# A change to a kernel

A Trainium2 kernel in raw Bass. Each change is traced through the code before it is run; then its result is given, and at the end why.

## The inputs

From the reference program:

~~~python
D_MODEL = 1024
BATCH = 1
SEQ = 256
DEPTH = 2
PLE_DIM = 256
N_HEADS = 16
HEAD_DIM = 64
ATT_DIM = N_HEADS * HEAD_DIM
NSA_KV_HEADS = 4
NSA_KV_DIM = NSA_KV_HEADS * HEAD_DIM
CMP_BLOCK = 32
CMP_STRIDE = 16
CMP_HIDDEN = 256
SEL_BLOCK = 64
SEL_TOPN = 16
WINDOW = 512
NSA_Q_BLOCK = 64
NSA_PROJ = ATT_DIM + 6 * NSA_KV_DIM + 3 * N_HEADS
MOBA_KV_HEADS = 4
MOBA_KV_DIM = MOBA_KV_HEADS * HEAD_DIM
MOBA_BLOCK = 256
MOBA_TOPK = 3
MOBA_Q_BLOCK = 16
N_GROUPS = 4
EXPERTS_PER_GROUP = 8
N_EXPERTS = N_GROUPS * EXPERTS_PER_GROUP
TOPK_IN_GROUP = 2
D_EXPERT = 128
NORM_EPS = 1e-6
FORCED_SCORE = 1e9
DEPTH_2 = 1
D_MIX = D_MODEL
D_POOL = D_MIX // 2
D_ATTN = D_MIX - D_POOL
POOL_WINDOWS = (2, 4, 8, 16)
N_POOL_GROUPS = len(POOL_WINDOWS)
POOL_GROUP_DIM = D_POOL // N_POOL_GROUPS
N_HEADS_2 = D_ATTN // HEAD_DIM
DILATION_PAIRS = ((128, 1), (512, 4), (2048, 16))
Q_BLOCK = 128
D_PROJ_IN = D_POOL + 3 * D_ATTN
D_FF = 2816
N_MOD = 9
EPS = 1e-6
_drawn_inputs = setup_inputs
def setup_inputs(seed=0):
    out = dict(first_inputs(seed))
    for name, value in second_inputs(seed + 1).items():
        if name != "x":
            out[name + "_2"] = value
    return out
def setup_inputs(seed=0):
    import zlib
    import numpy as np
    out = dict(_drawn_inputs(seed))
    spreads = {}
    factors = {'ln_ple': 2.721,
     'a_ck_pos': 4.009,
     'k_norm_shared': 3.111,
     'b_q_norm': 2.934,
     'moe_b_expert': 3.181,
     'b_ada_2': 4.014,
     'g_ffn1_2': 8.0,
     'g_mix_2': 6.733,
     'pool_scale_2': 8.0,
     'g_ffn2_2': 8.0}
    for name, (base, spread) in spreads.items():
        noise = np.random.default_rng([zlib.crc32(name.encode()), seed]).standard_normal(out[name].shape)
        drawn = base * np.exp(spread * noise) if base else spread * noise
        out[name] = jnp.asarray(drawn.astype(out[name].dtype))
    for name, factor in factors.items():
        out[name] = (out[name] * factor).astype(out[name].dtype)
    return out
~~~

## The kernel

This version passes the check below. Parts that the changes do not touch are left out, as marked.

~~~python
import collections
from contextlib import ExitStack
import numpy as np
import concourse.bass as bass
from concourse import mybir
ALU = mybir.AluOpType
ACT = mybir.ActivationFunctionType
F32 = mybir.dt.float32
F32R = mybir.dt.float32r
AX = mybir.AxisListType.X
P = 128
D = 1024
TT = 2
CH = 2048
RING = 6
NSEM = 8
WBUF = 3
# ... lines 18 to 23 left out
    at = 0
# ... lines 25 to 37 left out
    def up(self, name, *labels, by=1):
        self.count[name] += by
        for label in labels:
            self.value[label] = (self.handles[name], self.count[name])
        return self.handles[name]
    def restart(self):
        self.count, self.dry = {n: 0 for n in self.handles}, False
    def at(self, *label):
        if self.dry:
            return self.value.get(label, (self.handles["full"], 1))
        return self.value[label]
# ... lines 49 to 56 left out
def w_cols(w, c0, n):
    v = w.reshape(P, 8, -1)
    return [("split", v[:, 4 * i:4 * i + 4, c0:c0 + n]) for i in range(2)]
# ... lines 60 to 62 left out
def pairs_plan(n, gu, down, extra):
# ... lines 64 to 77 stand in the diff
def plan_stream(w):
    plan = []
    w_in = w["a_w_in"][0]
    def ada(stage, j):
        v = w["w_ada_2"][0].reshape(P, 8, -1)
        return [("ada", v[:, 2 * (q % 4):2 * (q % 4) + 2, 1024 * (q // 4):1024 * (q // 4) + 1024]) for q in ada_quarters(stage, j)]
    def compress(name):
        v = w[name][0].reshape(16, P, 256).transpose(1, 0, 2)
        return [("raw", v[:, 8 * i:8 * i + 8, :]) for i in range(2)]
    def rows(v):
        return [("split", v.reshape(2, P, D).transpose(1, 0, 2))]
    def experts(l):
# ... lines 90 to 97 left out
        def step(i, *cs):
            return [load(i, c) for c in cs]
        order = [("split", ("expert", l, c), store if c == 0 else None) for c in (0, 1, 2)] + step(0, 0, 1)
        for i in range(len(STEPS)):
# ... lines 102 to 110 stand in the diff
        if l == 1:
# ... lines 112 to 118 stand in the diff
        plan += experts(l)
        plan += rows(w["ple_w_proj"][l])
        for c in (0, 512):
            plan += w_cols(w["ple_w_gate"][l], c, 512)
    def ffn(i):
        g, u = (w[f"w{i}_{k}_2"][0].reshape(P, 8, -1) for k in ("gate", "up"))
        def gu(j):
            n = slice(256 * j, 256 * j + 256)
            return [("split", side_by_side(g[:, 4 * k:4 * k + 4, n], u[:, 4 * k:4 * k + 4, n])) for k in range(2)]
        def down(j):
            return rows(w[f"w{i}_down_2"][0][256 * j:256 * j + 256])
# ... lines 130 to 136 stand in the diff
    chunks, loads, first = [], [], {}
    for entry in plan:
# ... lines 139 to 149 left out
def program(nc, d, out, plan, first_chunk):
    with ExitStack() as ctx:
        def sb(name, shape, dt=F32):
            return ctx.enter_context(nc.sbuf_tensor(name, shape, dt))
        def ap(t, at, n, parts=P):
            return t[0:parts, at:at + n]
        ring = sb("ring", [P, RING, CH])
# ... lines 157 to 166 left out
        AR = sb("AR", [P, 11008])
# ... lines 168 to 171 left out
        S = sb("S", [P, 640])
# ... lines 173 to 183 left out
        split_no, splits_before, ada_no = {}, [], []
# ... lines 185 to 194 left out
        up, at = G.up, G.at
# ... lines 196 to 204 left out
        def half(hf):
            return slice(512 * hf, 512 * hf + 512)
# ... lines 207 to 215 left out
        KV = two(ap(AR, 5888, 3072))
# ... lines 217 to 236 left out
        def q_of(h, first=0):
            return (XL if h % 2 else XH)[:, first + h // 2, :]
# ... lines 239 to 247 left out
        moba_pairs = [[(h, KV[:, :, 256 + 64 * (h // 4):320 + 64 * (h // 4)]) for h in (2 * j, 2 * j + 1)] for j in range(8)]
# ... lines 249 to 255 stand in the diff
        YH, YL = KL[:, 0:1024], KL[:, 1024:2048]
        R = ap(AR, 6144, 1600)
        PL = ap(AR, 7744, 512)
        BR = AR[0:1, 6144:7168]
        GTB = two(ap(AR, 7168, 2048))
        GF = ap(AR, 9216, 1024)
        SC8 = S[:, 576:584]
# ... lines 263 to 269 left out
        RV, at_ = {}, 0
        for name, n in (("L", 36), ("mg", 1), ("sg", 1), ("gx", 4), ("og", 4), ("g_eq", 4), ("g_t", 4), ("g_m", 1), ("sel", 32), ("x", 8),
# ... lines 272 to 275 left out
            RV[name], at_ = v[:, :, 0] if n == 1 else v, at_ + 2 * n
        OFF = R[:, 1000:1004].rearrange("p (a n) -> p a n", a=2)
# ... lines 278 to 287 stand in the diff
            freed_by, turn_, held, chunk = {}, collections.Counter(), set(), [0]
            def bank(*key, by, hold=False, of=tuple(range(8))):
# ... lines 290 to 366 left out
            def out_project(stage, x, part=None):
                for hf in range(2):
                    project((stage, hf), x, lambda t: [("hps", stage, t, hf)])
                    if part is not None and hf == 0:
                        ada_sum(part)
# ... lines 372 to 456 left out
            def ada_sums(stage, j):
                for part in ada_due[stage, j]:
                    ada_sum(part)
            def gated(name, n, view, l):
# ... lines 461 to 467 left out
                        o = ps("gu", name, j, t)[:, :].rearrange("p (b n) -> p b n", b=hv(0).shape[1])
# ... lines 469 to 478 left out
                def turn_hidden(j):
                    b = bank("tn", name, j, by=[("htl", name, j)])
                    for t in range(TT):
                        e.wait_ge(*at("hid", name, j, t))
                    for x in range(2):
                        for t in range(TT):
                            ins = e.transpose(b[:, 256 * x + 128 * t:256 * x + 128 * t + 128], HID[:, j % 2, t, tok(x)], ID)
                    ins.then_inc(up("full", ("tn", name, j)))
# ... lines 487 to 505 left out
                for j in range(n):
# ... lines 507 to 516 left out
                    if j == 0:
                        for t in range(TT):
# ... lines 519 to 526 stand in the diff
            def experts(l):
                name = f"moe{l}"
                def gate_up_all(i, between=None):
# ... lines 530 to 534 left out
                    for t in range(TT):
                        o = ps("gu", name, 0, t)[:, :].rearrange("p (b n) -> p b n", b=4)
# ... lines 537 to 540 left out
                        labels = [("gu", name, 0, t)] if i else []
# ... lines 542 to 555 left out
                def gather():
                    e.wait_ge(*at("ga", l))
                    for k in range(8):
                        b = bank("ga", l, k, by=[("xs3", l, k)])
# ... lines 560 to 566 stand in the diff
                            ins = e.matmul(b[:, 41 * x:41 * x + 41], GA[:, t, 128 * x:128 * x + 128], RV["cwr"][:, t, :], start=x + t == 0, stop=x + t == 3)
# ... lines 568 to 574 stand in the diff
                def turn_all():
                    b = bank("tn", name, 0, by=[("htl", name, 0)])
# ... lines 577 to 602 left out
                    o = ps("gu", name, s)[:, :].rearrange("p (b n) -> p b n", b=4)
# ... lines 604 to 612 left out
                def turn_hidden(s):
                    b = bank("tn", name, s, by=[("htl", name, s)], of=(6, 7))
                    e.wait_ge(*at("hid", name, s))
                    for u in range(2):
                        ins = e.transpose(b[:, tok(u)], HID[:, s % 2, 0, tok(u)], ID)
                    ins.then_inc(up("full", ("tn", name, s)))
# ... lines 619 to 651 left out
# ... lines 652 to 660 stand in the diff
# ... lines 661 to 695 left out
            def nsa():
# ... lines 697 to 731 left out
                for j in range(2):
# ... lines 733 to 738 stand in the diff
# ... lines 739 to 747 left out
                def compressed(hf):
                    b = bank("cs", hf, by=[("cs", hf)], of=(4, 5))
                    e.wait_ge(*at("kb"))
                    e.wait_ge(*at("lo", ("qt", hf), 6))
                    for t in range(TT):
                        for j in range(8):
                            ins = e.matmul(b[:, 240 * t + 30 * j:240 * t + 30 * j + 30], q_of(8 * hf + j)[:, tok(t)],
                                           KB[:, 2 * hf + j // 4, :, :].rearrange("p a n -> p (a n)"), start=True, stop=True)
                    ins.then_inc(up("full", ("cs_full", hf)))
                def turn_compressed(hf):
                    b = bank("pct", hf, by=[("pct", hf)], of=(4, 5))
                    e.wait_ge(*at("pc", hf))
                    for t in range(TT):
                        ins = e.transpose(b[0:120, tok(t)], CS[:, t, 8 * hf:8 * hf + 8, :].rearrange("p h n -> p (h n)"), ID)
                    ins.then_inc(up("full", ("pct_full", hf)))
# ... lines 763 to 788 left out
            def mixer(stage):
# ... lines 790 to 800 left out
                for c in (2, 1, 0):
# ... lines 802 to 808 stand in the diff
# ... lines 809 to 822 left out
                attention("mixer", mix_pairs, keys, 4, ready, {0: pool_rest})
# ... lines 824 to 860 stand in the diff
                for n in ns:
                    k = split_no[n]
                    e.wait_ge(*at("land", n))
                    if k >= WBUF:
                        e.wait_ge(*at("used", k - WBUF))
                    e.activation(wh[:, k % WBUF, :], ring[:, n % RING, :], ACT.Copy, scale=1.0).then_inc(up("whi", ("whi", k)))
            def take(times=1, ahead=AHEAD):
                for _ in range(times):
                    split(chunks.due(ahead))
# ... lines 870 to 895 left out
            def high(name, n, dst, gain, both=False):
                for j in range(0, n, 2):
                    src = two(ps("th", name, j)[0:64, :])
                    e.wait_ge(*at("th", name, j))
                    for u in range(2):
                        ins = e.activation(dst(j + u)[0:64, :], src[:, u, :], ACT.Copy, scale=gain)
                        if both:
                            ins = e.activation(dst(j + u)[64:128, :], src[:, u, :], ACT.Copy, scale=gain)
                    ins.then_inc(up("act", ("hi", name, j)))
# ... lines 905 to 915 stand in the diff
# ... lines 916 to 931 left out
                    if i >= 3:
                        h = pairs[i - 3][1][0]
                        if h % 2:
                            j = h // 2
                            e.wait_ge(*at("o", name, j))
                            e.activation(XH[:, jo + j, :], ps("o", name, j)[:, 0:256], ACT.Copy, scale=1.0).then_inc(up("xraw", ("xh", name, j)))
            def ada_sums(stage, j):
                for part in ada_due[stage, j]:
                    if part % 3 == 2:
                        for hf in range(2):
# ... lines 942 to 950 stand in the diff
                        if j:
                            e.wait_ge(*at("hid", name, j - 1, t))
                        e.wait_ge(*at("gu", name, j, t))
                        e.activation(SG[t], ps("gu", name, j, t)[:, 0:256], ACT.Silu, scale=1.0).then_inc(up("act", ("sg", name, j, t)))
                def turn_hidden(j):
                    if j >= 2:
                        e.wait_ge(*at("down", name, j - 2))
                    e.wait_ge(*at("tn", name, j))
                    e.activation(HT[:, j % 2, 0, :], ps("tn", name, j)[:, :], ACT.Copy, scale=1.0).then_inc(up("act", ("hth", name, j)))
                take(2)
                hidden(0)
                for j in range(n):
                    if j + 1 < n:
                        take()
                        turn_hidden(j)
                        take()
# ... lines 967 to 981 stand in the diff
                split(chunks.one())
                rms(f"moe{l}", h_labels(stage))
                experts(l)
            def experts(l):
                name = f"moe{l}"
                gain = col(f"ffn{l}", 0, 8)
                def turn_hidden(s):
                    if s >= 2:
                        e.wait_ge(*at("down", name, s - 2))
                    e.wait_ge(*at("tn", name, s))
                    n = 256 if s else 512
                    e.activation(HT[:, s % 2, 0, 0:n], ps("tn", name, s)[:, 0:n], ACT.Copy, scale=1.0).then_inc(up("act", ("hth", name, s)))
# ... lines 994 to 1001 left out
                    e.activation(SG[s % 2], ps("gu", name, s)[:, 0:256], ACT.Silu, scale=CWS[:, x, 40:41]).then_inc(up("act", ("sg", name, s)))
# ... lines 1003 to 1015 left out
                for t in range(TT):
                    e.wait_ge(*at("gu", name, 0, t))
                    e.activation(SG[t], ps("gu", name, 0, t)[:, 0:256], ACT.Silu, scale=rs(t)).then_inc(up("act", ("sg", name, 0, t)))
                for k in range(8):
                    e.wait_ge(*at("gax", l, k))
# ... lines 1021 to 1031 stand in the diff
                hidden(1)
# ... lines 1033 to 1055 left out
            def nsa():
# ... lines 1057 to 1106 left out
                def weigh(hf):
                    v = CS[:, :, 8 * hf:8 * hf + 8, :]
                    e.wait_ge(*at("csub", hf))
                    for t in range(TT):
# ... lines 1111 to 1117 stand in the diff
                take(2)
                e.wait_ge(*at("rs", "kv"))
# ... lines 1120 to 1125 left out
                for c in range(2):
# ... lines 1127 to 1133 left out
                    if c == 0:
                        high("skt", 4, lambda j: KS[0][:, j, :], col("ks")[0:64, :], True)
                        root(qss[:, :, 0:8], "bqss", 0, 1).then_inc(up("act", ("broot", 0)))
# ... lines 1137 to 1143 stand in the diff
                def z_part(c):
                    take(2)
# ... lines 1146 to 1153 stand in the diff
                    e.wait_ge(*at("pm_full", g))
# ... lines 1155 to 1190 left out
            feature_major("ffn2", MT[:, 40:48], MT[:, 32:40], free=[("mod", 6), ("mod", 7)])
# ... lines 1192 to 1198 stand in the diff
                    h = wh[:, k % WBUF, :]
                    e.wait_ge(*at("whi", k))
                    e.tensor_tensor(wl[:, k % WBUF, :], ring[:, n % RING, :], h.bitcast(F32), ALU.subtract).then_inc(up("wlo", ("wlo", k)))
            def take(times=1, ahead=AHEAD):
                for _ in range(times):
                    split(chunks.due(ahead))
# ... lines 1205 to 1238 left out
            def out_project(stage, gate=None, parts=(), part=None):
                for hf in range(2):
                    take(2)
                    for t in range(TT):
                        add_to_h(stage, t, hf, ps("pj", (stage, hf), t), ("pj", (stage, hf), t), gate, parts)
                    if part is not None and hf == 0:
                        ada_turned(part)
# ... lines 1246 to 1267 left out
            def q_norm(name, root, c):
                v = qss[:, :, 8 * c:8 * c + 8]
                inverse(v, root, c).then_inc(up("dve", (name, "inv", c)))
                e.wait_ge(*at(name, "inv", c))
# ... lines 1272 to 1278 stand in the diff
                    e.wait_ge(*at("xh", name, j))
                    e.tensor_tensor(XL[:, jo + j, :], ps("o", name, j)[:, 0:256], XH[:, jo + j, :].bitcast(F32),
                                    ALU.subtract).then_inc(up("xsplit", ("xs", name, jo + j)))
                for i in range(n + 3):
# ... lines 1283 to 1290 left out
                    if 1 <= i <= n:
                        m = i - 1
                        _, sm, fa = stat(m)
# ... lines 1294 to 1303 left out
                    if 2 <= i < n + 2:
                        m = i - 2
                        if m >= 2:
# ... lines 1307 to 1315 stand in the diff
                        h = pairs[i - 3][1][0]
# ... lines 1317 to 1319 left out
            def ada_turned(part):
# ... lines 1321 to 1324 left out
                    e.tensor_reduce(dst[:, 4 * hf:4 * hf + 4], ps("ada", part, hf)[:, :].rearrange("p (a n) -> p a n", a=4), AX,
                                    ALU.add).then_inc(up("dve", ("turnsum", part, hf)))
# ... lines 1327 to 1332 left out
            def ada_sums(stage, j):
# ... lines 1334 to 1384 stand in the diff
                e.tensor_tensor(eq, x, mx.unsqueeze(2).broadcast_to([P, 2, n]), ALU.is_equal).then_inc(up("dve", ("eq", l, names)))
                e.wait_ge(*at("eq", l, names))
                e.scalar_tensor_tensor(out=t1, in0=eq, scalar=-100.0, in1=iota[:, 0:n].unsqueeze(1).broadcast_to([P, 2, n]), op0=ALU.mult,
                                       op1=ALU.add).then_inc(up("dve", ("t1", l, names)))
# ... lines 1389 to 1392 left out
            def tiles(l):
                rk, q, qs, c, tot, na, w = RK, RV["q"], RV["qs"], RV["c"][:, 0, :], RV["tot"][:, 0, :], RV["na"][:, 0, :], RV["w"]
                n0, n1 = (rk[:, 8:12].rearrange("p (a n) -> p a n", a=2)[:, :, i] for i in range(2))
                pairs = q.rearrange("p t (a n) -> p t a n", a=2)
# ... lines 1397 to 1406 left out
                e.wait_ge(*at(*then(e.tensor_reduce(qs[:, :, 0:2], pairs, AX, ALU.add), "qs", l)))
# ... lines 1408 to 1474 left out
            def gated(name, n, l):
                def hidden(j):
                    for t in range(TT):
                        b, dst = ps("gu", name, j, t), HID[:, j % 2, t, :]
# ... lines 1479 to 1483 left out
                def turn_hidden(j):
                    e.wait_ge(*at("hth", name, j))
                    e.tensor_tensor(HT[:, j % 2, 1, :], ps("tn", name, j)[:, :], HT[:, j % 2, 0, :].bitcast(F32),
                                    ALU.subtract).then_inc(up("dve", ("htl", name, j)))
                take(2)
# ... lines 1489 to 1509 stand in the diff
                take()
# ... lines 1511 to 1513 left out
            def experts(l):
# ... lines 1515 to 1525 left out
                    weighted(HID[:, s % 2, 0, :], ps("gu", name, s), SG[s % 2], CWS[:, STEPS[s - 1][0], 2 * s:2 * s + 2]).then_inc(up("dve", ("hid", name, s)))
                def turn_hidden(s):
                    n = 256 if s else 512
                    e.wait_ge(*at("hth", name, s))
                    e.tensor_tensor(HT[:, s % 2, 1, 0:n], ps("tn", name, s)[:, 0:n], HT[:, s % 2, 0, 0:n].bitcast(F32),
                                    ALU.subtract).then_inc(up("dve", ("htl", name, s)))
# ... lines 1532 to 1543 left out
                for t in range(TT):
                    e.wait_ge(*at("sg", name, 0, t))
                    weighted(HID[:, 0, t, :], ps("gu", name, 0, t), SG[t], cwr[:, t, 0:2]).then_inc(up("dve", ("hid", name, 0, t)))
                for k in range(8):
                    e.wait_ge(*at("xh3", l, k))
                    e.scalar_tensor_tensor(out=XSL[:, k, :], in0=ps("ga", l, k)[:, 0:384], scalar=gain[:, k:k + 1], in1=XSH[:, k, :].bitcast(F32),
                                           op0=ALU.mult, op1=ALU.subtract).then_inc(up("xsplit", ("xs3", l, k)))
# ... lines 1551 to 1559 stand in the diff
                hidden(1)
# ... lines 1561 to 1577 left out
            def ple(l):
# ... lines 1579 to 1582 left out
                for hf in range(2):
                    take(2)
                    for t in range(TT):
# ... lines 1586 to 1590 left out
                        e.tensor_tensor(dst, dst, tmp, ALU.add).then_inc(up("hnew", ("h", name, t, hf)))
            def nsa():
                feature_major("mix0")
                take()
                split(chunks.one())
# ... lines 1596 to 1601 stand in the diff
                            e.tensor_reduce(ss[:, t, 4 * c - 4:4 * c], heads(SQ[:, t, 256 * c - 256:256 * c]), AX, ALU.add).then_inc(up("dve", ("kvss", c, t)))
                def blocks(i):
# ... lines 1604 to 1610 left out
                    for g in range(4):
                        base = KK[i][:, g, :]
                        src = bass.AP(base.tensor, base.offset, [list(base.ap[0]), [2, 16], [16, 15]])
                        ins = e.tensor_tensor(BL[i][:, :, 15 * g:15 * g + 15], src, pos.unsqueeze(2).broadcast_to([P, 16, 15]), ALU.add)
# ... lines 1615 to 1620 stand in the diff
# ... lines 1621 to 1645 left out
# ... lines 1646 to 1651 stand in the diff
# ... lines 1652 to 1685 left out
                def normalise(hf):
                    v, m = parts(hf)
                    e.wait_ge(*at("cexp", hf))
                    e.wait_ge(*at(*then(e.tensor_reduce(m, v, AX, ALU.add), "csum", hf)))
                    e.wait_ge(*at(*then(e.tensor_scalar(m, m, 1e-30, None, ALU.max), "csum2", hf)))
                    e.wait_ge(*at(*then(e.reciprocal(m, m), "cinv", hf)))
                    e.wait_ge(*at(*then(e.tensor_tensor(m, m, GT[:, :, 24 * hf:24 * hf + 24:3], ALU.mult), "cgate", hf)))
                    for t in range(TT):
                        ins = e.tensor_tensor(v[:, t, :, :], v[:, t, :, :], m[:, t, :].unsqueeze(2).broadcast_to([P, 8, 15]), ALU.mult)
                    ins.then_inc(up("dve", ("pc", hf)))
                def turn_compressed(hf):
                    e.wait_ge(*at("pct_full", hf))
# ... lines 1698 to 1704 stand in the diff
                take(2)
                for t in range(TT):
                    e.wait_ge(*at("skvsq", t))
                    e.tensor_reduce(ss2[:, t, 0:4], heads(SQ[:, t, 0:256]), AX, ALU.add).then_inc(up("dve", ("skvss", t)))
# ... lines 1709 to 1714 left out
                for c in range(2):
                    take(2)
                    for t in range(TT):
                        e.wait_ge(*at("bqsq", c, t))
                        e.tensor_reduce(qss[:, t, 8 * c:8 * c + 8], heads(SQ[:, t, :]), AX, ALU.add).then_inc(up("dve", ("bqss", c, t)))
# ... lines 1720 to 1722 left out
# ... lines 1723 to 1729 stand in the diff
                feature_major("mix2")
                def pool_split(g):
# ... lines 1732 to 1734 left out
                    e.tensor_tensor(XL[:, g, :], pooled(g), XH[:, g, :].bitcast(F32), ALU.subtract).then_inc(up("xsplit", ("xs", "mixer", g)))
                def pool_rest():
                    pool_split(2)
# ... lines 1738 to 1747 stand in the diff
# ... lines 1748 to 1757 left out
            e.tensor_copy(KR[:, 0:280], AR[:, 128:408]).then_inc(up("dve", ("fixed",)))
# ... lines 1759 to 1769 stand in the diff
            diagonals("ffn1")
            feature_major("ffn1")
# ... lines 1772 to 1778 stand in the diff
            gated("ffn2", 11, "ffn2")
# ... lines 1780 to 1788 left out
        def gpsimd_program(e):
            def add_to_h(stage, hf):
                dst = H[:, 0, half(hf)]
                e.wait_ge(*at("hps", stage, 0, hf))
                e.tensor_tensor(dst, dst, XN[:, 0, half(hf)], ALU.add).then_inc(up("hpool", ("h", stage, 0, hf)))
# ... lines 1794 to 1799 stand in the diff
# ... lines 1800 to 1819 left out
            wait_h("o1")
            p_rows(1)
            wait_h("ple1")
# ... lines 1823 to 1830 stand in the diff
            e.dma_start(XNF[:, 0:1536], d["ag"]).then_inc(up("ag", ("ag",), by=16), 16)
            for hf in range(2):
                add_to_h("o2", hf)
# ... lines 1834 to 1839 stand in the diff
# ... lines 1840 to 1889 left out
    mult = (dist >= 0) * ((dist <= 128) * 1.0 + (dist % 4 == 0) + (dist % 16 == 0))
# ... lines 1891 to 1908 left out
    before = np.triu(np.ones((P, P), np.float32), 1)
# ... lines 1910 to 1936 left out
    chunks, plan, first_chunk = plan_stream(inp)
# ... lines 1938 to 1955 left out
~~~

## The check

Each version is built for the chip and then run in the instruction-level simulator with its race detector on. The run must end, and the outputs must be finite and agree with the reference within bounds. A version can fail by a data race, a semaphore race, a deadlock, NaN or inf, wrong values, a read of memory that it has not written, or a refusal by the build. The simulator fills memory that was never written with NaN and refuses most reads of bytes that still belong to an earlier tile. The race detector takes semaphore waits and drains, with what follows from them, as order. Queue order serves between TensorE's matmuls and transposes, except in the row-tile case below; on another engine it does not order a compute instruction's write after an earlier compute instruction's read, whatever the distance. It also counts as data races, when nothing orders them, two engines on one PSUM bank and 32-partition quadrant, reads included; two matmuls from different row tiles of one tiling mode into one bank and quadrant; and two Pool instructions in which different Q7 cores both read or both write the same 16 partitions, the cores being counted from each operand's start partition. A wait on an engine's compute instruction covers its earlier compute instructions. Most reads of SBUF or PSUM bytes last written under another tensor's name are refused, padding included.

## Change 1, to the kernel above

~~~diff
--- before.py
+++ after.py
@@ -64,14 +64,14 @@
     plan = gu(0)
     for j in range(n):
         more = extra(j)
-        plan += (gu(j + 1) if j + 1 < n else []) + more[:-1] + down(j) + more[-1:]
+        step = gu(j + 1) if j + 1 < n else []
+        plan += step[:1] + more[:1] + step[1:] + more[1:] + down(j)
     return plan
-ADA = {"nsa": (0,), "moba": (1,), "ffn1": (2, 3, 4, 5, 6), "mixer": (7,), "ffn2": (8,)}
-ADA_STEPS = {"nsa": (0, 1), "moba": (0, 1), "ffn1": (1, 9), "mixer": (1, 2), "ffn2": (1, 6)}
+ADA = {"kv": (0,), "nsa": (1,), "ffn1": (2, 3, 4, 5, 6), "mixer": (7,), "ffn2": (8,)}
+ADA_STEP = {"kv": 1, "nsa": 4, "ffn1": 2, "mixer": 1, "ffn2": 1}
 def ada_quarters(stage, j):
-    n, (start, steps) = 4 * len(ADA[stage]), ADA_STEPS[stage]
-    i = j - start
-    return [4 * ADA[stage][q // 4] + q % 4 for q in range(min(n, n * i // steps), min(n, n * (i + 1) // steps))] if i >= 0 else []
+    n, each = 4 * len(ADA[stage]), ADA_STEP[stage]
+    return [4 * ADA[stage][q // 4] + q % 4 for q in range(min(n, each * j), min(n, each * j + each))]
 STEPS = [(0, j) for j in range(1, 8)] + [(1, j) for j in range(8, 16)] + [(2, i) for i in range(4)]
 def side_by_side(*parts):
     return np.stack([v.reshape(P, -1) for v in parts], axis=1)
@@ -102,9 +102,9 @@
             order += (step(i + 1, 0, 1) if i + 1 < len(STEPS) else []) + step(i, 2)
         return order
     plan += [("raw", w_in.reshape(P, 8, -1)[:, :, 2560:2608])]
-    for c in (1024, 1536, 2048):
-        plan += w_cols(w_in, c, 512)
-    plan += compress("a_ck_w1") + w_cols(w_in, 0, 512) + compress("a_cv_w1") + w_cols(w_in, 512, 512) + ada("nsa", 0)
+    for i, c in enumerate((1024, 1536, 2048)):
+        plan += w_cols(w_in, c, 512) + ada("kv", i)
+    plan += compress("a_ck_w1") + w_cols(w_in, 0, 512) + ada("kv", 3) + compress("a_cv_w1") + w_cols(w_in, 512, 512) + ada("nsa", 0)
     for c in (0, 512):
         plan += w_rows(w["a_w_out"][0], c)
     for l in range(2):
@@ -112,7 +112,6 @@
             plan += w_cols(w["w_kv_shared"], 0, 512)
             for c in (0, 512):
                 plan += w_cols(w["b_w_q"][0], c, 512)
-            plan += ada("moba", 0)
             for c in (0, 512):
                 plan += w_rows(w["b_w_out"][0], c)
         plan += [("raw", np.concatenate([w["moe_w_group"][l].reshape(P, 8, 4), w["moe_w_expert"][l].reshape(P, 8, 32)], axis=2))]
@@ -130,7 +129,7 @@
         return pairs_plan(11, gu, down, lambda j: ada(f"ffn{i}", j))
     plan += ffn(1)
     for i, c in enumerate((1024, 512, 0, 1536)):
-        plan += w_cols(w["w_in_2"][0], c, 512) + (ada("mixer", i) if i < 3 else [])
+        plan += w_cols(w["w_in_2"][0], c, 512) + ada("mixer", i)
     for c in (0, 512):
         plan += w_rows(w["w_out_2"][0], c)
     plan += ffn(2)
@@ -249,7 +248,7 @@
         mix_pairs = [[(h, Z[:, :, 1536 + 64 * h:1600 + 64 * h]) for h in (2 * j, 2 * j + 1)] for j in range(4)]
         SG = [ap(AR, 256 * i, 256) for i in range(2)]
         HID = ap(AR, 512, 1024).rearrange("p (j a n) -> p j a n", j=2, a=2)
-        ACC = [ap(AR, at_, 1024) for at_ in (9984, 9984, 1536, 2560, 1536, 2560, 1536, 1536, 2560)]
+        ACC = [ap(AR, at_, 1024) for at_ in (9984, 9984, 1536, 2560, 1536, 2560, 1536, 9216, 2560)]
         XSH, XSL = (v[:, :].rearrange("p (t n) -> p t n", t=8) for v in (XHT, XLT))
         GA = two(ap(AR, 8256, 768))
         GT3 = TT_[:, :].rearrange("p (a n) -> p a n", a=3)
@@ -278,10 +277,11 @@
         RK = R[:, 1004:1016]
         GS = R[:, 1016:1017]
         CWS = R[:, 1024:1147].rearrange("p (a n) -> p a n", a=3)
-        ada_due, part_order = {}, (0, 1, 2, 3, 4, 5, 6, 7, 8)
+        REUSED = {1: 0, 4: 2, 5: 3, 6: 4, 8: 5}
+        ada_due, part_order = {}, [p for stage in ADA for p in ADA[stage]]
         for stage in ("ffn1", "ffn2"):
             for j in range(12):
-                ada_due[stage, j] = [q // 4 for i in ((j - 1,) if j < 10 else () if j == 10 else (9, 10)) for q in ada_quarters(stage, i) if q % 4 == 3]
+                ada_due[stage, j] = [q // 4 for q in ada_quarters(stage, j - 1) if q % 4 == 3] if j else []
         def h_labels(stage):
             return [("h", stage, t, hf) for t in range(TT) for hf in range(2)]
         def tensor_program(e):
@@ -519,8 +519,6 @@
                             for hf in range(2):
                                 bank("y", name, t, hf, by=[("hps", name, t, hf)], hold=True)
                     down(j)
-                if l is not None:
-                    ada_sums(l, n)
                 for t in range(TT):
                     for hf in range(2):
                         let_go("y", name, t, hf)
@@ -560,7 +558,7 @@
                         e.matmul(b[:, 0:384], H[:, 0, k:D:8], GA[:, 0, :], start=True, stop=False)
                         e.matmul(b[:, 0:384], H[:, 1, k:D:8], GA[:, 1, :], start=False, stop=True).then_inc(up("full", ("gax", l, k)))
                 def gather_weights():
-                    b = bank("cws", l, by=[("cws", l)])
+                    b = bank("cws", l, by=[("cws", l)], of=(4, 5))
                     e.wait_ge(*at("cwr", l))
                     for x in range(3):
                         for t in range(TT):
@@ -568,7 +566,7 @@
                     ins.then_inc(up("full", ("cwx", l)))
                 def turn_gather():
                     for t in range(TT):
-                        b = bank("gt", l, t, by=[("gt", l, t)])
+                        b = bank("gt", l, t, by=[("gt", l, t)], of=(6, 7))
                         for x in range(3):
                             ins = e.transpose(b[:, tok(x)], GA[:, t, 128 * x:128 * x + 128], ID)
                         ins.then_inc(up("full", ("gtx", l, t)))
@@ -652,9 +650,9 @@
                 narrow_rows(name, 36, [("logits", l)])
                 gate_up_all(1, ranks)
                 gather()
-                turn_gather()
                 turn_all()
                 gather_weights()
+                turn_gather()
                 down_all()
                 gate_up(1, 0)
                 gate_up(1, 1)
@@ -733,6 +731,7 @@
                     ins = e.matmul(b[0:60, 0:64], HTS[0][:, j, :], w2[:, j, :], start=j == 0, stop=j == 1)
                 ins.then_inc(up("full", ("kc",)))
                 project("q1", "mix0", lambda t: [("qsq", 1, t)])
+                ada_sum(0)
                 turn_heads(("qt", 0), QN[:, :, 0:512], 8, [("qn", 0)])
                 b = bank("kct", by=[("kb",)], of=(6, 7))
                 e.wait_ge(*at("kcn"))
@@ -802,7 +801,7 @@
                     project_z(c)
                 turn_heads("zk", Z[:, :, 1024:1536], 8, [("z", 2, 1)])
                 project_z(3)
-                ada_sum(7)
+                ada_sum(6)
                 turn_heads("zq", Z[:, :, 512:1024], 8, [("z", 1, 1)])
                 e.wait_ge(*at("ag"))
                 e.wait_ge(*at("wp"))
@@ -824,37 +823,37 @@
             e.wait_ge(*at("ident"))
             e.wait_ge(*at("cols"))
             nsa()
-            out_project("o0", "nsa", 0)
+            out_project("o0", "nsa", 1)
             moe(0, "o0")
             ple(0, "moe0")
             moba("ple0")
-            out_project("o1", "moba", 1)
+            out_project("o1", "moba")
             moe(1, "o1")
             ple(1, "moe1")
             feature_major("ffn1", h_labels("ple1"), diagonal=True)
             gated("ffn1", 11, ffn_view, "ffn1")
             mixer("ffn1")
-            out_project("o2", "mixer")
+            out_project("o2", "mixer", 7)
             feature_major("ffn2", h_labels("o2"), diagonal=True)
             gated("ffn2", 11, ffn_view, "ffn2")
         class Ahead:
             def __init__(self):
+                self.order = [n for n in range(len(plan)) if plan[n][0] != "ada"]
                 self.taken, self.next = 0, 0
             def due(self, ahead):
                 n, out = self.taken, []
                 self.taken += 1
-                while self.next < len(plan) and self.next <= n + ahead:
-                    if self.next in split_no:
-                        if split_no[self.next] - WBUF >= splits_before[n]:
+                while self.next < len(self.order) and self.next <= n + ahead:
+                    c = self.order[self.next]
+                    if c in split_no:
+                        if split_no[c] - WBUF >= splits_before[self.order[n]]:
                             break
-                        out.append(self.next)
+                        out.append(c)
                     self.next += 1
                 return out
             def one(self):
-                while self.next not in split_no:
-                    self.next += 1
                 self.next += 1
-                return [self.next - 1]
+                return [self.order[self.next - 1]]
         def scalar_program(e):
             chunks = Ahead()
             def split(ns):
@@ -905,11 +904,9 @@
             def root(v, *ready):
                 e.wait_ge(*at(*ready))
                 return e.activation(v, v, ACT.Sqrt, scale=1.0 / 64, bias=epsc[0:v.shape[0], 0:1])
-            def attention(name, pairs, jo, hooks={}, quarter=0):
+            def attention(name, pairs, jo, hooks={}):
                 n = len(pairs)
                 for i in range(n + 3):
-                    if quarter and i < n and i % quarter == 0:
-                        take()
                     if i < n:
                         mn, sm, _ = stat(i)
                         if i >= 3:
@@ -942,9 +939,6 @@
                             e.wait_ge(*at("adasum", part, hf))
                             e.activation(GTB[:, part // 3 % 2, half(hf)], ps("ada", part, hf)[:, :], ACT.Copy,
                                          scale=1.0 if part == 5 else 0.5).then_inc(up("act", ("gate", part, hf)))
-            def ada_takes(stage, j, last):
-                qs = ada_quarters(stage, j)
-                take(len(qs[-1:] if last else qs[:-1]))
             def gated(name, n, l):
                 def hidden(j):
                     for t in range(TT):
@@ -967,15 +961,9 @@
                         hidden(j + 1)
                         if l is not None:
                             ada_sums(l, j)
-                    if l is not None:
-                        ada_takes(l, j, 0)
                     take(1, 1 if j == n - 1 else AHEAD)
                     if j == n - 2:
                         turn_hidden(n - 1)
-                    if l is not None:
-                        ada_takes(l, j, 1)
-                if l is not None:
-                    ada_sums(l, n)
             def moe(l, stage):
                 feature_major(f"moe{l}", col(f"ffn{l}", 0, 8))
                 narrow(f"moe{l}", 36)
@@ -1021,11 +1009,11 @@
                     e.activation(XSH[:, k, :], ps("ga", l, k)[:, 0:384], ACT.Copy, scale=gain[:, k:k + 1]).then_inc(up("xraw", ("xh3", l, k)))
                     if k == 3:
                         take()
+                turn_hidden(0)
                 for t in range(TT):
                     e.wait_ge(*at("gtx", l, t))
                     e.activation(GT3[:, :, tok(t)], ps("gt", l, t)[:, 0:384].rearrange("p (a n) -> p a n", a=3), ACT.Copy,
                                  scale=1.0).then_inc(up("act", ("gt", l, t)))
-                turn_hidden(0)
                 take()
                 take()
                 take()
@@ -1111,7 +1099,7 @@
                         ins = e.activation(v[:, t, :, :], v[:, t, :, :], ACT.Exp, scale=1.0)
                     ins.then_inc(up("act", ("cexp", hf)))
                 attention("nsa", nsa_pairs, 0, {0: lambda: high(("qt", 1), 8, lambda j: q_of(8 + j), S[0:64, 8:9]),
-                                                1: lambda: weigh(0), 4: lambda: weigh(1)}, 4)
+                                                1: lambda: weigh(0), 4: lambda: weigh(1)})
             def moba(stage):
                 feature_major("kv", col("kv", 0, 8))
                 rms("kv", h_labels(stage))
@@ -1137,7 +1125,7 @@
                 e.wait_ge(*at("g8", "bq"))
                 root(qss[:, :, 8:16], "bqss", 1, 1).then_inc(up("act", ("broot", 1)))
                 high(("bt", 0), 8, q_of, S[0:64, 8:9])
-                attention("moba", moba_pairs, 0, {0: lambda: high(("bt", 1), 8, lambda j: q_of(8 + j), S[0:64, 8:9])}, 2)
+                attention("moba", moba_pairs, 0, {0: lambda: high(("bt", 1), 8, lambda j: q_of(8 + j), S[0:64, 8:9])})
             def mixer(stage):
                 rms("mix2", h_labels(stage))
                 feature_major("mix2", MT[:, 24:32], MT[:, 16:24], free=[("mod", 3), ("mod", 4)])
@@ -1146,8 +1134,6 @@
                     for t in range(TT):
                         e.wait_ge(*at("pj", ("z", c), t))
                         e.activation(Z[:, t, half(c)], ps("pj", ("z", c), t)[:, :], ACT.Copy, scale=0.125 if c == 1 else 1.0).then_inc(up("act", ("z", c, t)))
-                    if c < 3:
-                        take(len(ada_quarters("mixer", 2 - c)))
                 def pool_mean(g):
                     if g >= 2:
                         e.wait_ge(*at("xs", "mixer", g - 2))
@@ -1192,7 +1178,7 @@
             gated("ffn2", 11, "ffn2")
             rms("end", h_labels("ffn2"))
         def vector_program(e):
-            chunks = Ahead()
+            chunks, pieces = Ahead(), {"n": 0}
             def split(ns):
                 for n in ns:
                     k = split_no[n]
@@ -1272,7 +1258,7 @@
                 for t in range(TT):
                     ins = spread(heads(QN[:, t, half(c)]), v[:, t, :], 8)
                 ins.then_inc(up("dve", (name, c)))
-            def attention(name, pairs, jo, gated=False, hooks={}, part=None):
+            def attention(name, pairs, jo, gated=False, hooks={}, extra=0):
                 n = len(pairs)
                 late = []
                 def rest(j):
@@ -1307,9 +1293,8 @@
                             e.wait_ge(*at("va", name, m - 2, 1))
                         e.wait_ge(*at("tu", name, m, 1))
                         e.tensor_copy(PT[2 * (m % 2) + 1], ps("tu", name, m, 1)[:, 0:384]).then_inc(up("dve", ("pt", name, m, 1)))
-                    if part is not None and i < n:
-                        for k in range(16 * i // n, 16 * (i + 1) // n):
-                            ada_piece(part, k)
+                    if i < n:
+                        ada_pieces(extra)
                     if late:
                         rest(late.pop())
                     if i >= 3:
@@ -1334,51 +1319,27 @@
                 for part in ada_due[stage, j]:
                     if part % 3 != 2:
                         ada_turned(part)
-            def ada_take(q):
-                take()
-                part, f, a = q // 4, q % 4, ACC[q // 4]
-                n = ada_no[4 * part_order.index(part) + f]
-                r = ring[:, n % RING, :]
-                e.wait_ge(*at("land", n))
-                if q == 0:
-                    e.wait_ge(*at("silu_c"))
-                if f == 0 and part in (4, 5, 6, 8):
-                    e.wait_ge(*at("adasum", {4: 2, 5: 3, 6: 4, 8: 5}[part], 1))
-                for t in range(2):
-                    c, v = SC8[:, 2 * f + t:2 * f + t + 1], r[:, 1024 * t:1024 * t + 1024]
-                    if f + t == 0:
+            def ada_pieces(k):
+                for _ in range(k):
+                    if pieces["n"] == 16 * len(part_order):
+                        return
+                    part, i = part_order[pieces["n"] // 16], pieces["n"] % 16
+                    n, r, hf = ada_no[pieces["n"] // 4], i // 2, i % 2
+                    if i % 4 == 0:
+                        e.wait_ge(*at("land", n))
+                    if pieces["n"] == 0:
+                        e.wait_ge(*at("silu_c"))
+                    c, v, a = SC8[:, r:r + 1], ring[:, n % RING, 1024 * (r % 2) + 512 * hf:1024 * (r % 2) + 512 * hf + 512], ACC[part][:, half(hf)]
+                    if i == 0 and part in REUSED:
+                        e.wait_ge(*at("adasum", REUSED[part], 1))
+                    if r == 0:
                         ins = e.tensor_scalar(a, v, c, None, ALU.mult)
                     else:
-                        e.wait_ge(*at("adaq", 8 * part + 2 * f + t - 1))
+                        e.wait_ge(*at("piece", part, i - 2))
                         ins = e.scalar_tensor_tensor(out=a, in0=v, scalar=c, in1=a, op0=ALU.mult, op1=ALU.add)
-                    labels = [("raw", n)] if t else []
-                    if t and f == 3 and part % 3 != 2:
-                        labels.append(("ada", part))
-                    ins.then_inc(up("dve", ("adaq", 8 * part + 2 * f + t), *labels))
-                if f == 3 and part % 3 == 2:
-                    e.wait_ge(*at("adaq", 8 * part + 7))
-                    e.wait_ge(*at("br", part))
-                    e.tensor_tensor(a[0:1, :], a[0:1, :], BR, ALU.add).then_inc(up("dve", ("ada", part)))
-            def ada_piece(part, k):
-                n, r, hf = ada_no[4 * part_order.index(part) + k // 4], k // 2, k % 2
-                if k % 4 == 0:
-                    take()
-                    e.wait_ge(*at("land", n))
-                c, v, a = SC8[:, r:r + 1], ring[:, n % RING, 1024 * (r % 2) + 512 * hf:1024 * (r % 2) + 512 * hf + 512], ACC[part][:, half(hf)]
-                if r == 0:
-                    e.wait_ge(*at("silu_c"))
-                    ins = e.tensor_scalar(a, v, c, None, ALU.mult)
-                else:
-                    e.wait_ge(*at("piece", part, k - 2))
-                    ins = e.scalar_tensor_tensor(out=a, in0=v, scalar=c, in1=a, op0=ALU.mult, op1=ALU.add)
-                ins.then_inc(up("dve", ("piece", part, k), *([("raw", n)] if k % 4 == 3 else []), *([("ada", part)] if k == 15 else [])))
-            def ada_takes(stage, j, last):
-                qs = ada_quarters(stage, j)
-                for q in qs[-1:] if last else qs[:-1]:
-                    ada_take(q)
-            def ada_step(stage, j):
-                for q in ada_quarters(stage, j):
-                    ada_take(q)
+                    labels = ([("raw", n)] if i % 4 == 3 else []) + ([("ada", part)] if i == 15 and part % 3 != 2 else [])
+                    ins.then_inc(up("dve", ("piece", part, i), *labels))
+                    pieces["n"] += 1
             def first_of(l, x, mx, n, names, ready):
                 eq, t1, mn, oh = (RV[k] for k in names)
                 e.wait_ge(*at(*ready))
@@ -1489,21 +1450,18 @@
                 hidden(0)
                 for j in range(n):
                     if j + 1 < n:
+                        pieces_now = 4 * len(ada_quarters(l, j))
                         take()
+                        ada_pieces(5 * pieces_now // 8)
                         turn_hidden(j)
                         take()
+                        ada_pieces(pieces_now - 5 * pieces_now // 8)
                         hidden(j + 1)
                         if l is not None:
                             ada_sums(l, j)
-                    if l is not None:
-                        ada_takes(l, j, 0)
                     take(1, 1 if j == n - 1 else AHEAD)
                     if j == n - 2:
                         turn_hidden(n - 1)
-                    if l is not None:
-                        ada_takes(l, j, 1)
-                if l is not None:
-                    ada_sums(l, n)
             def moe(l):
                 name = f"moe{l}"
                 feature_major(name)
@@ -1551,9 +1509,9 @@
                     if k == 5:
                         take()
                 turn_hidden(0)
-                take()
                 e.wait_ge(*at("cwx", l))
                 e.tensor_copy(CWS[:, :, :], ps("cws", l)[:, 0:123].rearrange("p (a n) -> p a n", a=3)).then_inc(up("dve", ("cws", l)))
+                take()
                 beyond(l)
                 take()
                 take()
@@ -1596,6 +1554,7 @@
                 rms("mix0")
                 def kv_part(c):
                     take(2)
+                    ada_pieces(4)
                     for t in range(TT):
                         if c:
                             e.wait_ge(*at("kvsq", c, t))
@@ -1615,6 +1574,8 @@
                     ins.then_inc(up("dve", ("bl", i)))
                 def q_part(c):
                     take(2)
+                    if c == 0:
+                        ada_pieces(4)
                     for t in range(TT):
                         e.wait_ge(*at("qsq", c, t))
                         e.tensor_reduce(qss[:, t, 8 * c:8 * c + 8], heads(SQ[:, t, :]), AX, ALU.add).then_inc(up("dve", ("qss", c, t)))
@@ -1646,6 +1607,7 @@
                 q_part(1)
                 low(("qt", 0), 8, q_of, q_of, S[:, 8:9])
                 q_norm("qn", "qroot", 1)
+                ada_turned(0)
                 def compressed_keys():
                     e.wait_ge(*at("kct"))
                     kv = ps("kct")[0:64, 0:60].rearrange("p (g n) -> p g n", g=4)
@@ -1698,7 +1660,7 @@
                     e.tensor_copy(PCT[:, 256 * hf:256 * hf + 256], ps("pct", hf)[0:120, 0:256]).then_inc(up("dve", ("pct", hf)))
                 attention("nsa", nsa_pairs, 0, True,
                           {0: first_hook, 1: lambda: compressed(0), 2: lambda: normalise(0), 3: lambda: turn_compressed(0),
-                           4: lambda: compressed(1), 5: lambda: normalise(1), 6: lambda: turn_compressed(1)}, 0)
+                           4: lambda: compressed(1), 5: lambda: normalise(1), 6: lambda: turn_compressed(1)}, 1)
             def moba():
                 feature_major("kv")
                 rms("kv")
@@ -1723,7 +1685,7 @@
                 low(("bt", 0), 8, q_of, q_of, S[:, 8:9])
                 q_norm("bn", "broot", 1)
                 attention("moba", moba_pairs, 0, False,
-                          {0: lambda: low(("bt", 1), 8, lambda j: q_of(8 + j), lambda j: q_of(8 + j), S[:, 8:9])}, 1)
+                          {0: lambda: low(("bt", 1), 8, lambda j: q_of(8 + j), lambda j: q_of(8 + j), S[:, 8:9])})
             def mixer():
                 rms("mix2")
                 diagonals("mix2")
@@ -1738,10 +1700,11 @@
                     pool_split(3)
                 for i in range(3):
                     take(2)
-                    ada_step("mixer", i)
+                    ada_pieces(4)
                 low("zk", 8, lambda j: KS[1][:, j, :], lambda j: KS[0][:, j, :], None, True)
                 take(2)
-                ada_turned(7)
+                ada_pieces(4)
+                ada_turned(6)
                 low("zq", 8, lambda j: q_of(j, 4), lambda j: q_of(j, 4), None)
                 e.wait_ge(*at("lm"))
                 e.tensor_copy(TH, ND[:, :]).then_inc(up("dve", ("th",)))
@@ -1759,11 +1722,11 @@
             e.wait_ge(*at("cols"))
             e.wait_ge(*at("iota"))
             nsa()
-            out_project("o0", part=0)
+            out_project("o0", part=1)
             moe(0)
             ple(0)
             moba()
-            out_project("o1", part=1)
+            out_project("o1")
             moe(1)
             ple(1)
             rms("ffn1")
@@ -1772,7 +1735,7 @@
             gated("ffn1", 11, "ffn1")
             sum_up("ffn1", 11, GTB[:, 0, :], [2])
             mixer()
-            out_project("o2", GTB[:, 1, :], [5])
+            out_project("o2", GTB[:, 1, :], [5], 7)
             rms("ffn2")
             diagonals("ffn2")
             feature_major("ffn2")
@@ -1794,6 +1757,10 @@
             def wait_h(stage):
                 for label in h_labels(stage):
                     e.wait_ge(*at(*label))
+            def add_bias(part):
+                e.wait_ge(*at("br", part))
+                e.wait_ge(*at("piece", part, 15))
+                e.tensor_tensor(ACC[part][0:1, :], ACC[part][0:1, :], BR, ALU.add).then_inc(up("pool", ("ada", part)))
             def bias_row(part):
                 e.dma_start(BR, d["b_ada_2"][:, 1024 * part:1024 * part + 1024]).then_inc(up("br", ("br", part), by=16), 16)
             def p_rows(l):
@@ -1823,8 +1790,9 @@
             e.dma_start(ND[:, :], d["lm"]).then_inc(up("lm", ("lm",), by=16), 16)
             e.dma_start(WP, d["w_pool_2"][0].rearrange("g c n -> c g n")).then_inc(up("wp", ("wp",), by=16), 16)
             bias_row(2)
-            e.wait_ge(*at("ada", 2))
+            add_bias(2)
             bias_row(5)
+            add_bias(5)
             for hf in range(2):
                 add_to_h("ffn1", hf)
             e.wait_ge(*at("fm", "mix2", 3))
@@ -1834,6 +1802,7 @@
             wait_h("o2")
             bias_row(8)
             e.dma_start(GF, d["g_final_2"].unsqueeze(0).broadcast_to([P, D])).then_inc(up("gf", ("gf",), by=16), 16)
+            add_bias(8)
             for hf in range(2):
                 add_to_h("ffn2", hf)
         def sync_program(e):
~~~

### Trace

1. Hunks in order.
- `pairs_plan`, `ADA`, `ADA_STEP`, `ada_quarters`: chunk order and quarters per step.
- `plan_stream`: ada chunks move into the kv stage; moba's are dropped; mixer gets four.
- `ACC[7]` moves from AR 1536 to AR 9216.
- `REUSED`, `part_order`, `ada_due`: bookkeeping for parts.
- Tensor: the final `ada_sums(l, n)` goes; cws gets banks 4,5 and gt banks 6,7; `turn_gather` moves after `gather_weights`; `ada_sum(0)` moves into nsa, `ada_sum(6)` into the mixer, and part 7 into o2.
- `Ahead`: walks only non-ada chunks.
- Scalar: the takes for ada go; `turn_hidden(0)` comes before the gt copies.
- Vector: `ada_pieces` replaces `ada_take` and `ada_piece`; the cws copy comes before a take; `ada_turned(0)` and `ada_turned(6)` are placed anew.
- Pool: `add_bias` for parts 2, 5 and 8; `e.wait_ge(*at("ada", 2))` is removed.

2. Do the piece counts cover each part? `kv_part` runs for c = 0, 1, 2 at 4 pieces each, and `q_part(0)` adds 4: 16, which is part 0. In nsa attention the call is `ada_pieces(1)` for each i < n. The old call took every fourth pair and covered four chunks, so n = 16: part 1. ffn1 has 20 quarters at 2 per step, so j = 0..9 gives 8 pieces each (5 then 3), 80 in all: parts 2 to 6. The mixer gives 3×4 + 4 = 16: part 7. ffn2 gives 4 pieces at j = 0..3: part 8. The total is 144 = 16·9.

3. Are the sums issued after the parts? In ffn1, step j holds quarters 8+2j and 9+2j. Part 2 ends at j = 1 and is due at j = 2; parts 3, 4 and 5 are due at 4, 6 and 8. Part 6 ends at j = 9 and is due at j = 10, where vector's loop does not call `ada_sums` because `j + 1 < n` is false. The mixer's `ada_turned(6)` collects it, matching tensor's `ada_sum(6)`. Tensor's own call in the loop is left out. In ffn2, part 8 is due at j = 4.

4. ACC reuse: part 4 first writes AR 1536 at step 4 after `adasum` of 2, issued at step 2. Part 5 at step 6 needs 3, due at 4. Part 6 at step 8 needs 4, due at 6. Part 8 needs 5. Part 1 needs 0. Each is met by `e.wait_ge(*at("adasum", REUSED[part], 1))`, and each prerequisite is issued on tensor before that point.

5. Part 7 now lies at AR 9216..10240, which is GF. Does the GF DMA overwrite it too soon? It follows `wait_h("o2")`, and the hf = 1 labels need tensor's hf = 1 project, issued after `ada_sum(part)` at hf = 0. TensorE completes matmuls in program order, so the read of ACC[7] is over. Any other mixer users of that range would stand in lines left out.

6. Accumulation inside `ada_pieces`: piece i waits on `("piece", part, i - 2)`, the same half one row earlier. For i = 2 that is piece 0, half 0. Read after write is ordered. The ring chunk is released by `("raw", n)` at i % 4 == 3, and an increment on an engine's compute instruction covers its earlier compute instructions. At i % 4 == 0 the land wait is present.

7. `Ahead`: `one` no longer skips raw chunks. In nsa the preceding `take()` moves past chunk 0 (the raw one), since next <= n + ahead holds at 0, and the following entries are splits. In moe the raw logits chunk precedes the experts; its exact take is in a line left out. Every ada take was removed from both engines: `ada_takes`, `ada_step`, the quarter take and the scalar mixer take. The two counters therefore stay aligned.

8. Ring deadlock? In ffn1 the order is gu, ada, gu, ada, down within 6 slots. Vector takes once, runs 5 pieces (one whole ada chunk and one piece of the next), takes again, then runs the last 3. The value of `AHEAD` is left out, so a numeric bound cannot be formed; no printed cycle appears.

9. Banks: cws waits on (4,5) and gt on (6,7). Vector copies cws after `turn_hidden(0)`; scalar turns hidden before the gt copies; tensor issues `turn_all`, weights, gt. The three orders agree, so no circular wait shows. `ada_sum(0)` banks are freed by `ada_turned(0)`, which needs only the q turns issued just after and no kct result.

10. Pool code. The new add is `e.tensor_tensor(ACC[part][0:1, :], ACC[part][0:1, :], BR, ALU.add)`: both inputs in SBUF on partition 0, legal for GpSimd. It waits on `br` and on piece 15, which covers piece 14 on the same engine. Consumers wait on `("ada", part)`, now raised by Pool for 2, 5, 8 and by vector for the others, matching `part % 3 != 2`. Whether the `"pool"` semaphore exists is in a line left out.

11. BR is one buffer, AR[0:1, 6144:7168], 1024 fp32 on partition 0. The Pool sequence is now `bias_row(2)`, `add_bias(2)`, `bias_row(5)`, `add_bias(5)`. What orders the second DMA's write of BR after the first add's read? Before, vector did the add and Pool executed `e.wait_ge(*at("ada", 2))` before `bias_row(5)`. That wait is deleted. `bias_row` is only `e.dma_start(BR, ...)` with no wait. In `add_bias(2)` both waits precede the add: `br` covers the first DMA and `piece` covers vector. Nothing waits on `("ada", 2)`, the add's own increment, before the DMA.

12. Could queue order serve? The reader is a Pool instruction and the writer a DMA issued from the same queue. The Trainium skill's GPSIMD page says completion gates only what waits on the instruction's semaphore and does not hold back the next Pool instruction; the check likewise takes semaphore waits and drains, not Pool's queue order, for a write after an earlier Pool compute instruction's read. Could an indirect path exist? The waits on Pool between the add and the DMA number zero, so none can. The 4 KiB of part 5's bias may land under part 2's add. This holds on every schedule as an unordered pair.

13. The later reuse differs: `bias_row(8)` follows `wait_h("o2")`, whose t = 0 labels come from Pool's own `add_to_h("o2", hf)`, after `add_bias(5)` in that engine. That wait covers the read.

14. Weighing: the piece counts, ACC reuse and GF close on printed lines. The BR overwrite between `add_bias(2)` and `bias_row(5)` is unordered on every schedule, and it is the only fault found. The forecast is a data race on BR, reported before values are compared.

Verdict before the run: it fails with a data race (chance of passing: 12 in 100).

### Result

The version failed with a data race.

~~~text
RaceCondition: Single-core race (core 0)
WRITE(AR) without proper synchronization with prior op READ(AR) which is Pool instruction #27, but this WRITE is only synchronized with Pool instructions through #19. The current op is SDMA packets on SWDGE queue 0 (qPoolDynamic) engines 0,1,2,3,4,5,6,7,8,9,10,11,12,13,14,15 (#7 on engine 0).
Prior Instruction I-809 :  PL TensorTensor wait:S[s_dve]>=503 out=[dt.float32@AR_set+1536:[[11008, 1], [1, 1024]]] in=[dt.float32@AR_set+1536:[[11008, 1], [1, 1024]], dt.float32@AR_set+6144:[[11008, 1], [1, 1024]]] op=AluOpType.add  update:S[s_pool]++1
Current Instruction I-810 :  PL DMACopy out=[dt.float32@AR_set+6144:[[11008, 1], [64, 16], [1, 64]]] in=[dt.float32@b_ada_2_dram_set+5120:[[64, 16], [1, 1], [1, 64]]] queue=qPoolDynamic mode=Copy oob_is_err=True cce_op=AluOpType.bypass single_packet=False ant_dge_precooked=False  update:S[s_br]+=16
~~~

## Trying a fix

Step 11 found this fault. I-809 is the add of `add_bias(2)`, reading BR at AR+6144 as Pool #27; I-810 is the DMA of `bias_row(5)`, source offset 5120 = 1024·5, covered only through #19. The repair must wait on `("ada", 2)` between them.

~~~diff
--- before.py
+++ after.py
@@ -1792,4 +1792,5 @@
             bias_row(2)
             add_bias(2)
+            e.wait_ge(*at("ada", 2))
             bias_row(5)
             add_bias(5)
~~~

The wait is on the add's own completion, so the read of BR ends before the DMA is issued. It closes no cycle: the add needs only part 2's bias and pieces. `bias_row(8)` is already behind `add_bias(5)` through `wait_h("o2")`. What remains is what the stopped run hid: any other users of AR 9216 in the mixer, the ring order there and the bank order, which rest partly on left-out lines. A pass is more likely than not. Chance of passing: 81 in 100.

The patched version passed the check.

The run confirms that one wait removes the reported race and that no further fault stops the check; the patched version was not run on a chip. It cures the fault: the refill of `BR` is issued after the add has completed. "must wait on `("ada", 2)`" is too narrow, since the check also takes a drain as order. Only the overlap of that add with the refill is given up.

## Why change 1 failed

The deciding rule is the check's own: it takes semaphore waits and drains as order, and on engines other than TensorE, queue order does not order a write after an earlier compute instruction's read. Before the change VectorE did the add and raised `("ada", 2)`, and Pool waited for it before issuing the refill.

Harm on a chip is not settled (not run). The Trainium skill says that completion does not hold back the next Pool instruction. It also has Q7 cores 0 and 1 generate the descriptors, and has each core start its next instruction once its share of the last is finished. Core 0, which owns partition 0, may therefore have finished its read before the DMA can write. That is an inference from these statements, and no run on a chip is shown.

The trace in hindsight. The trace's forecast was right, by the right cause. Steps 11 and 12 decided it, and both hold.

Step 10 left open whether the `"pool"` semaphore exists; the message shows `s_pool` raised by I-809. Step 13's claim for `bias_row(8)` fits the patched version, which adds no wait there and passes.

Steps 2 (n = 16 in nsa), 5, 7 and 8 rested partly on left-out lines, so step 14 says too much where it has the piece counts and `GF` close on printed lines. The patched version passes with one added wait, so the run shows no fault in the piece counts, the `GF` reuse or the take counts, and the ring progress that step 8 left without a bound holds in the simulator. The trace named no second fault.

To carry over. When work that reads a buffer moves onto the engine that also issues the DMA refilling it, check that a wait that covers that work's completion, or a drain, still stands before the DMA. A wait that looks redundant because both now share a queue is the one that orders the refill after the read.
